# A change to a kernel

A Trainium2 kernel in Tile for eight cores. Each change is traced through the code before it is run; then its result is given, and at the end why.

## The inputs

From the reference program:

~~~python
D_MODEL = 1024
BATCH = 1
SEQ = 256
DEPTH = 2
DN_HEADS = 8
DN_DK = 128
DN_DV = 128
DN_CONV = 4
DN_CHUNK = 64
SB_HEADS = 8
SB_DH = 64
SB_BLOCK = 128
D_FF = 3584
N_EXPERTS = 8
TOP_K = 2
MOE_BLOCK = 128
EPS = 1e-6
N_DENSE = (DEPTH + 1) // 2
N_MOE = DEPTH // 2
N_BRANCH = 2
DN_QK = DN_HEADS * DN_DK
DN_V = DN_HEADS * DN_DV
SB_W = SB_HEADS * SB_DH
_WIDTHS = (2 * DN_QK + DN_V, DN_V, DN_HEADS, DN_HEADS, SB_W, SB_W, SB_W, N_BRANCH * D_MODEL)
IN_COLS = sum(_WIDTHS)
SPLIT_AT = tuple(int(s) for s in np.cumsum(_WIDTHS)[:-1])
kernel_name = "hybrid_deltanet_stickbreaking_moe_adaln"
_drawn_inputs = setup_float32
def setup_float32(seed: int = 0) -> dict:
    key = jax.random.key(0)
    ks = jax.random.split(key, 26)
    f32 = jnp.float32
    def nrm(k, shape, scale):
        return jax.random.normal(k, shape, f32) * scale
    L = DEPTH
    dt = jnp.exp(jax.random.uniform(ks[9], (L, DN_HEADS), f32, math.log(1e-3), math.log(1e-1)))
    return {
        "x": nrm(ks[0], (BATCH, SEQ, D_MODEL), 1.0),
        "c": nrm(ks[1], (BATCH, D_MODEL), 1.0),
        "ada_w": nrm(ks[2], (L, D_MODEL, 6 * D_MODEL), 0.5 * D_MODEL ** -0.5),
        "ada_b": nrm(ks[3], (L, 6 * D_MODEL), 0.02),
        "norm_mix": 1.0 + nrm(ks[4], (L, D_MODEL), 0.05),
        "norm_ffn": 1.0 + nrm(ks[5], (L, D_MODEL), 0.05),
        "w_in": nrm(ks[6], (L, D_MODEL, IN_COLS), D_MODEL ** -0.5),
        "conv_w": nrm(ks[7], (L, DN_CONV, 2 * DN_QK + DN_V), DN_CONV ** -0.5),
        "dn_a_log": jnp.log(jax.random.uniform(ks[8], (L, DN_HEADS), f32, 1.0, 16.0)),
        "dn_dt_bias": dt + jnp.log(-jnp.expm1(-dt)),
        "dn_out_norm": 1.0 + nrm(ks[10], (L, DN_DV), 0.05),
        "w_up_dn": nrm(ks[11], (L, DN_V, D_MODEL), DN_V ** -0.5),
        "w_up_sb": nrm(ks[12], (L, SB_W, D_MODEL), SB_W ** -0.5),
        "w_out": nrm(ks[13], (L, D_MODEL, D_MODEL), D_MODEL ** -0.5),
        "ffn_w1": nrm(ks[14], (N_DENSE, D_MODEL, D_FF), D_MODEL ** -0.5),
        "ffn_w3": nrm(ks[15], (N_DENSE, D_MODEL, D_FF), D_MODEL ** -0.5),
        "ffn_w2": nrm(ks[16], (N_DENSE, D_FF, D_MODEL), D_FF ** -0.5),
        "router_w": nrm(ks[17], (N_MOE, D_MODEL, N_EXPERTS), D_MODEL ** -0.5),
        "router_b": nrm(ks[18], (N_MOE, N_EXPERTS), 0.01),
        "moe_w1": nrm(ks[19], (N_MOE, N_EXPERTS, D_MODEL, D_FF), D_MODEL ** -0.5),
        "moe_w3": nrm(ks[20], (N_MOE, N_EXPERTS, D_MODEL, D_FF), D_MODEL ** -0.5),
        "moe_w2": nrm(ks[21], (N_MOE, N_EXPERTS, D_FF, D_MODEL), D_FF ** -0.5),
        "final_norm": 1.0 + nrm(ks[22], (D_MODEL,), 0.05),
    }
def setup_float32(seed=0):
    import zlib
    import numpy as np
    out = dict(_drawn_inputs(seed))
    spreads = {}
    factors = {'norm_mix': 2.989, 'dn_out_norm': 5.083, 'router_b': 32.734, 'norm_ffn': 4.529}
    for name, (base, spread) in spreads.items():
        noise = np.random.default_rng([zlib.crc32(name.encode()), seed]).standard_normal(out[name].shape)
        drawn = base * np.exp(spread * noise) if base else spread * noise
        out[name] = __import__('jax').numpy.asarray(drawn.astype(out[name].dtype))
    for name, factor in factors.items():
        out[name] = (out[name] * factor).astype(out[name].dtype)
    return out
def setup_inputs():
    return {k: jnp.asarray(v).astype(jnp.bfloat16) for k, v in setup_float32(0).items()}
~~~

## The kernel

This version passes the check below. Parts that the changes do not touch are left out, as marked.

~~~python
import numpy as np
import concourse.bass as bass
from concourse import mybir
ALL = ("core_a", "core_b", "hbm")
F32 = mybir.dt.float32
F16 = mybir.dt.float16
BF = mybir.dt.bfloat16
ALU = mybir.AluOpType
AF = mybir.ActivationFunctionType
AX = mybir.AxisListType
GROUPS = [list(range(8))]
EPS = 1e-6
LN_SET = "natural_log_exp_and_others"
SILU_SET = "silu_and_others"
NW = 962
C_K, C_Q, C_V, C_SV, C_BA, C_SQ, C_Z, C_GD, C_GS = 0, 128, 256, 384, 448, 450, 578, 706, 834
def input_shard_spec():
    return {
        "c": (None, ALL),
        "ada_w": (None, ALL, None),
        "norm_ffn": (None, ALL),
        "final_norm": (ALL,),
# ... lines 23 to 52 left out
T_ID, T_TRIU, T_TRILS, T_TRIUS, T_CAPQ, T_CAPLT, T_CAPL, T_IOTA, T_LV0 = range(9)
N_TAB = 15
def kernel(tc, ins, outs):
    nc = tc.nc
    pid = nc.partition_id()
    table = nc.inline_tensor(_tables())
    DEP = lambda cls: mybir.DependencyInfo(cls, mybir.DependencyReason.DATA)
    NOSYNC, SYNC = mybir.DependencyClass.NoSync, mybir.DependencyClass.Sync
    sb = tc.sbuf_pool(name="sb", bufs=1)
    sbw = tc.sbuf_pool(name="sbw", bufs=1)
    bigp = tc.sbuf_pool(name="big", bufs=1)
    psp = tc.psum_pool(name="psp", bufs=1)
    with sb as sb, sbw as sbw, bigp as big, psp as psp:
        rot = {"banks": list(range(8)), "i": 0}
        def bank(b, dt=F32):
            return psp.tile([128, 512 if dt == F32 else 1024], dt, name=f"ps{b}", tag=f"ps{b}")
        def ps(dt=F32):
            rot["i"] += 1
            return bank(rot["banks"][rot["i"] % len(rot["banks"])], dt)
        def S(shape, dt, name, tag=None):
            return sb.tile(shape, dt, name=name, tag=tag or name)
        CH = 8192
        A0, A1 = 14 * CH, 20 * CH
        reg = {"next": A0, "off": {}, "on": True}
        SZ = {F32: 4, F16: 2, BF: 2}
        def WO(shape, dt, name, tag=None, bufs=1):
            return sbw.tile(shape, dt, name=name, tag=tag or name, bufs=bufs)
        def RX(shape, name):
            t = sbw.tile([128, 8 * 258], F16, name=name, tag="rx", bufs=3)
            return t[0:shape[0], 0:8 * shape[2]].rearrange("p (r f) -> p r f", r=8)
        def W(shape, dt, name, bufs=1):
            if not reg["on"]:
                return WO(shape, dt, name)
            if name == "X" and name not in reg["off"]:
                reg["off"]["X"] = reg["next"]
                reg["next"] += 3072
            if name not in reg["off"]:
                size = (int(np.prod(shape[1:])) * SZ[dt] + 31) // 32 * 32
                reg["off"][name] = reg["next"]
                reg["next"] += size * bufs
                assert reg["next"] <= A1, (name, reg["next"] - A1)
            return big.tile(shape, dt, name=name, tag="A_" + name, offset=reg["off"][name], bufs=bufs)
        phase = {"pre": None, "insts": []}
        def act_phase(set_name):
            pre = nc.scalar.preload_act_table_set(set_name)
            for i in phase["insts"]:
                tc.add_manual_dep(pre.ins, i.ins.name, DEP(NOSYNC), reason="table order")
            phase["pre"], phase["insts"] = pre, []
        def act(out, in_, func, **kw):
            i = nc.scalar.activation(out, in_, func, **kw)
            if phase["pre"] is not None:
                tc.add_manual_dep(i.ins, phase["pre"].ins.name, DEP(NOSYNC), reason="table order")
            phase["insts"].append(i)
            return i
        act_phase(LN_SET)
        def bt(shape, dt, name, off):
            return big.tile(shape, dt, name=name, offset=off)
        w_in = [big.tile([128, 8, NW], BF, name=f"w_in{l}", tag="w_in", offset=12 * CH, bufs=1) for l in range(1)]
        f1 = bt([128, 8, 448], BF, "f1", 6 * CH)
        f3 = bt([128, 8, 448], BF, "f3", 6 * CH + 7168)
        f2 = bt([112, 4, 1024], BF, "f2", 6 * CH + 14336)
        ada = [bt([128, 6144], BF, "ada0", 9 * CH), bt([128, 6144], BF, "ada1", 9 * CH + 12288)]
        tab = S([128, N_TAB, 128], F16, "tab")
        tsrc = table[:].rearrange("p (n f) -> p n f", f=128)
        nc.scalar.dma_start(out=tab[:, 0:2, :], in_=tsrc[:, 0:2, :])
        cT = S([128, 1], BF, "cT")
        nc.sync.dma_start(out=cT[:], in_=ins["c"][:, :].rearrange("o p -> p o"))
        nc.sync.dma_start(out=ada[0][:, 0:2048], in_=ins["ada_w"][0, :, 0:2048])
        xf = big.tile([128, 2, 1024], BF, name="xf", offset=A0)
        reg["next"] += 4096
        nc.sync.dma_start(out=xf[:], in_=ins["x"][0].rearrange("(t p) d -> p t d", p=128))
        V_AB, V_CW, V_NM, V_NF, V_FN, V_ON, V_ABA, V_NMA = 0, 12, 36, 38, 40, 41, 43, 59
        NV = 67
        vrow = S([NV, 128], BF, "vrow")
        nc.scalar.dma_start(out=vrow[V_ABA:V_ABA + 16, :], in_=ins["ada_b"][0, 0:2048].rearrange("(r c) -> r c", c=128))
        nc.scalar.dma_start(out=vrow[V_NMA:V_NMA + 8, :], in_=ins["norm_mix"][0].rearrange("(r c) -> r c", c=128))
        nc.scalar.dma_start(out=vrow[12:36, :], in_=ins["conv_w"].rearrange("l i (s c) -> (l i s) c", s=3)[:, bass.ds(pid * 128, 128)])
        nc.scalar.dma_start(out=vrow[0:12, :], in_=ins["ada_b"].rearrange("l (s c) -> (l s) c", s=6)[:, bass.ds(pid * 128, 128)])
        nc.scalar.dma_start(out=vrow[36:38, :], in_=ins["norm_mix"][:, bass.ds(pid * 128, 128)])
        nc.scalar.dma_start(out=vrow[38:40, :], in_=ins["norm_ffn"][:, :])
        nc.scalar.dma_start(out=vrow[40:41, :], in_=ins["final_norm"][:].unsqueeze(0))
        nc.scalar.dma_start(out=vrow[41:43, :], in_=ins["dn_out_norm"][:, :])
        alog = S([128, 2], BF, "alog")
        nc.scalar.dma_start(out=alog[:], in_=ins["dn_a_log"][:, :].rearrange("l o -> o l").broadcast_to([128, 2]))
        dtb = S([128, 2], BF, "dtb")
        nc.scalar.dma_start(out=dtb[:], in_=ins["dn_dt_bias"][:, :].rearrange("l o -> o l").broadcast_to([128, 2]))
        xb = S([128, 2, 128], BF, "xb")
        nc.scalar.dma_start(out=xb[:], in_=ins["x"][0].rearrange("(t p) d -> p t d", p=128)[:, :, bass.ds(pid * 128, 128)])
        nc.scalar.dma_start(out=tab[:, 2:N_TAB, :], in_=tsrc[:, 2:N_TAB, :])
        rbb = S([128, 8], BF, "rbb")
        nc.scalar.dma_start(out=rbb[:], in_=ins["router_b"][:, :].broadcast_to([128, 8]))
        rw = S([128, 8], BF, "rw")
        nc.scalar.dma_start(out=rw[:], in_=ins["router_w"][0])
        wba = [S([128, 8, 16], BF, f"wba{l}", "wba") for l in range(1)]
        def load_w_in(l):
            src = ins["w_in"][l].rearrange("(k p) c -> p k c", p=128)
            if l:
                w_in.append(big.tile([128, 8, NW], BF, name=f"w_in{l}", tag="w_in", offset=12 * CH, bufs=1))
            t = w_in[l]
            o = pid * 128
            for dst, base in ((C_K, 1024), (C_Q, 0), (C_V, 2048)):
                nc.sync.dma_start(out=t[:, :, dst:dst + 128], in_=src[:, :, bass.ds(o + base, 128)])
            wb = wba[0] if l == 0 else S([128, 8, 16], BF, "wba1", "wba")
            nc.sync.dma_start(out=wb[:], in_=src[:, :, 4096:4112])
            h = pid * 64
            for dst, base in ((C_SV, 4112 + 1024), (C_SQ, 4112), (C_SQ + 64, 4112 + 512)):
                nc.sync.dma_start(out=t[:, :, dst:dst + 64], in_=src[:, :, bass.ds(h + base, 64)])
            for dst, base in ((C_Z, 3072), (C_GD, 5648), (C_GS, 6672)):
                nc.sync.dma_start(out=t[:, :, dst:dst + 128], in_=src[:, :, bass.ds(o + base, 128)])
            nc.vector.tensor_copy(t[:, :, C_BA:C_BA + 2], wb[:].rearrange("p k (a h) -> p k a h", a=2)[:, :, :, bass.ds(pid, 1)].rearrange("p k a h -> p k (a h)"))
        load_w_in(0)
        nc.sync.dma_start(out=ada[0][:, 2048:6144], in_=ins["ada_w"][0, :, 2048:6144])
        wud, wus, wo = [], [], []
        def load_up(l):
            a = S([128, 8, 128], BF, f"wud{l}", "wud")
            nc.sync.dma_start(out=a[:], in_=ins["w_up_dn"][l].rearrange("(k p) c -> p k c", p=128))
            b = S([64, 8, 128], BF, f"wus{l}", "wus")
            nc.sync.dma_start(out=b[:], in_=ins["w_up_sb"][l].rearrange("(k p) c -> p k c", p=64))
            c = S([128, 8, 128], BF, f"wo{l}", "wo")
            nc.sync.dma_start(out=c[:], in_=ins["w_out"][l].rearrange("(k p) c -> p k c", p=128))
            wud.append(a), wus.append(b), wo.append(c)
        load_up(0)
        nc.sync.dma_start(out=ada[1][:], in_=ins["ada_w"][1])
        nc.sync.dma_start(out=f1[:], in_=ins["ffn_w1"][0].rearrange("(k p) c -> p k c", p=128))
        nc.sync.dma_start(out=f3[:], in_=ins["ffn_w3"][0].rearrange("(k p) c -> p k c", p=128))
        nc.sync.dma_start(out=f2[:], in_=ins["ffn_w2"][0].rearrange("(k p) c -> p k c", p=112))
        def load_moe():
            for i in range(7):
                for j, (lst, nm) in enumerate(((m1, "moe_w1"), (m3, "moe_w3"))):
                    t = bt([128, 8, 512], BF, f"{nm}_{i}", (2 * i + j) * CH)
                    nc.sync.dma_start(out=t[:], in_=ins[nm][0, 0].rearrange("(k p) c -> p k c", p=128)[:, :, i * 512:(i + 1) * 512])
                    lst.append(t)
        def load_w2(i):
            t = bt([128, 4, 1024], BF, f"moe_w2_{i}", (14 + i if i < 6 else 0) * CH)
            nc.sync.dma_start(out=t[:], in_=ins["moe_w2"][0, 0].rearrange("(k p) c -> p k c", p=128)[:, i * 4:(i + 1) * 4, :])
            m2.append(t)
        m1, m3, m2 = [], [], []
        T = lambda n: tab[:, n, :]
        id16 = T(T_ID)
        idbf = S([128, 128], BF, "idbf")
# ... lines 193 to 195 left out
        triu = S([128, 128], F32, "triu")
        nc.vector.tensor_copy(triu[:], T(T_TRIU))
        trils = S([128, 128], F32, "trils")
        nc.vector.tensor_copy(trils[:], T(T_TRILS))
        ones32 = S([128, 128], F32, "ones32")
        nc.vector.memset(ones32[:], 1.0)
        onesbf = S([128, 128], BF, "onesbf")
# ... lines 203 to 205 left out
        nc.vector.memset(epsc[:, 1:2], EPS * 128.0)
        mhalf = S([128, 2], F32, "mhalf")
        nc.vector.memset(mhalf[:], -0.5)
        pv = ps(BF)
        nc.tensor.transpose(pv[:, 0:NV], vrow[:], idbf[0:NV, 0:NV])
        vec = S([128, NV], F32, "vec")
        nc.vector.tensor_copy(vec[:], pv[:, 0:NV])
        sumw = S([128, 2, 3], F32, "sumw")
# ... lines 214 to 218 left out
        def build_diag(l):
            for i in range(12):
                nc.vector.tensor_scalar(diag[l][:, i, :], idbf[:], vec[:, V_CW + 12 * l + i:V_CW + 12 * l + i + 1], None, op0=ALU.mult)
        px = ps(BF)
        for t in range(2):
            nc.tensor.transpose(px[:, 128 * t:128 * t + 128], xb[:, t, :], idbf[:])
        xs = S([128, 256], F32, "xs")
        nc.vector.tensor_copy(xs[:], px[:, 0:256])
        cact = S([128, 2], F16, "cact")
        c32 = S([128, 1], F32, "c32")
        cc_ = S([128, 1], F32, "cc_")
# ... lines 230 to 237 left out
        def bcast(out, in_, pattern, kind="repeat"):
            with tc.collective(replica_groups=GROUPS, shared_outs=[out], sems=1) as cc:
                inc = cc.remote_dma_broadcast_einops(out, in_, remote_sem=cc.sems[0], **{kind: pattern})
                cc.wait_inc(cc.sems[0], inc, acquire=[out])
# ... lines 242 to 258 left out
        wsc = S([128, 4], F32, "wsc")
        def make_wsc(l, which):
            nrm = V_NM + l if which == 0 else V_NF + l
            s = 1 if which == 0 else 4
            nc.vector.scalar_tensor_tensor(wsc[:, 2 * l + which:2 * l + which + 1], mods[l][:, s:s + 1], 1.0, vec[:, nrm:nrm + 1], op0=ALU.add, op1=ALU.mult)
# ... lines 264 to 267 left out
        pad = ps()
        for j in range(2):
            for r in range(8):
                o = 2 * (8 * j + r)
                nc.tensor.matmul(pad[:, o:o + 2], ada[0][:, j * 1024 + r * 128:j * 1024 + r * 128 + 128], cact[:], start=True, stop=True)
        snda = S([128, 16], F32, "snda")
        nc.vector.reduce_sum(snda[:], pad[:, 0:32].rearrange("p (n e) -> p n e", e=2), axis=AX.X)
        rcva = S([128, 8, 16], F32, "rcva")
        bcast(rcva[:], snda[:], "R p f -> S p R f")
        ssq = S([128, 2], F32, "ssq")
        for t in range(2):
            junk = W([128, 1024], BF, "X")
            act(junk[:], xf[:, t, :], AF.Square, accum_out=ssq[:, t:t + 1])
        reda = S([128, 16], F32, "reda")
        nc.vector.reduce_sum(reda[:], rcva[:].rearrange("p r n -> p n r"), axis=AX.X)
        nc.vector.tensor_tensor(reda[:], reda[:], vec[:, V_ABA:V_ABA + 16], ALU.add)
        wsa = S([128, 8], F32, "wsa")
        nc.vector.scalar_tensor_tensor(wsa[:], reda[:, 8:16], 1.0, vec[:, V_NMA:V_NMA + 8], op0=ALU.add, op1=ALU.mult)
        ha0 = sbw.tile([128, 8 * 258], F16, name="ha0", tag="rx", bufs=3)[:].rearrange("p (r f) -> p r f", r=8)
        hl0 = sbw.tile([128, 8 * 258], F16, name="hl0", tag="rx", bufs=3)[:].rearrange("p (r f) -> p r f", r=8)
        nc.vector.tensor_copy(ha0[:, :, 256:257].rearrange("p r o -> p (r o)"), reda[:, 0:8])
        for k in range(8):
# ... lines 290 to 292 left out
            else:
                act(ha0[:, k, 0:256], xk_, AF.Copy, scale=wsa[:, k:k + 1])
            nc.vector.scalar_tensor_tensor(hl0[:, k, 0:256], xk_, wsa[:, k:k + 1], ha0[:, k, 0:256], op0=ALU.mult, op1=ALU.subtract)
        def stats_part(n_extra=0, extra=None):
            sq = WO([128, 256], F32, "dg")
            act(sq[:], xs[:], AF.Square)
            p = ps()
            for t in range(2):
                nc.tensor.matmul(p[:, t:t + 1], sq[:, 128 * t:128 * t + 128], ones32[:, 0:1], start=True, stop=True)
            if extra:
                extra(p)
            st = WO([128, 2 + n_extra], F32, f"sts{n_extra}")
            nc.vector.tensor_copy(st[:], p[:, 0:2 + n_extra])
            sa = WO([128, 8, 2 + n_extra], F32, f"sta{n_extra}")
            return st, sa
        def bcast2(out, in_, sa, st):
            with tc.collective(replica_groups=GROUPS, shared_outs=[out, sa], sems=2) as cc:
                i0 = cc.remote_dma_broadcast_einops(out, in_, remote_sem=cc.sems[0], repeat="R p f -> S p R f")
                i1 = cc.remote_dma_broadcast_einops(sa, st, remote_sem=cc.sems[1], repeat="R p f -> S p R f")
                cc.wait_inc(cc.sems[1], i1, acquire=[sa])
                cc.wait_inc(cc.sems[0], i0, acquire=[out])
        def stats_sum(sa, n):
            red = WO([128, n], F32, f"str{n}")
            nc.vector.reduce_sum(red[:], sa[:].rearrange("p r n -> p n r"), axis=AX.X)
            return red
        def send_h(l, which):
            pay = WO([128, 258], F16, "pay")
            i = 2 * l + which
            nc.vector.tensor_scalar(pay[:, 0:256], xs[:], wsc[:, i:i + 1], None, op0=ALU.mult)
            s = 0 if which == 0 else 3
            nc.vector.tensor_copy(pay[:, 256:258], mods[l][:, s:s + 1].to_broadcast([128, 2]))
            st, sa = stats_part()
            ha = RX([128, 8, 258], "ha")
            bcast2(ha[:], pay[:], sa[:], st[:])
            return ha, stats_sum(sa, 2)
        def mk_rb(red):
            p = ps()
            for t in range(2):
                nc.tensor.matmul(p[:, 128 * t:128 * t + 128], red[:, t:t + 1].to_broadcast([128, 128]), id32[:], start=True, stop=True)
            rb = WO([128, 256], F32, "rb")
            act(rb[:], p[:, 0:256], AF.Ln, scale=1.0 / 1024, bias=epsc[:, 0:1])
            act(rb[:], rb[:], AF.Exp, scale=-0.5)
            return rb
        def weave(main, fill, have):
            debt = 0.0
            for gap in main:
                if isinstance(gap, str):
                    while gap not in have:
                        next(fill)
                    continue
                debt += gap or 0.0
                while debt > 0:
                    try:
                        debt -= next(fill) or 0.0
                    except StopIteration:
                        break
            for _ in fill:
                pass
        def rotator(banks):
            st = {"i": -1}
            def nxt(dt=F32):
                st["i"] += 1
                return bank(banks[st["i"] % len(banks)], dt)
            return nxt
        def mixer(l, hook=None):
# ... lines 358 to 361 left out
                ha, red = send_h(l, 0)
                hl = None
            rb = mk_rb(red)
            w = w_in[l]
            psm, psf = rotator(range(8)), rotator([4, 5, 6, 7])
            def proj(c0, n, alloc):
                p = alloc()
                for k in range(8):
                    nc.tensor.matmul(p[0:n, 0:257], w[:, k, c0:c0 + n], ha[:, k, 0:257], start=(k == 0), stop=(k == 7 and hl is None))
                    yield 0.14
                    if hl is not None:
                        nc.tensor.matmul(p[0:n, 0:256], w[:, k, c0:c0 + n], hl[:, k, 0:256], start=False, stop=(k == 7))
                        yield 0.14
                return p
            def run(g):
                try:
                    while True:
                        next(g)
                except StopIteration as e:
                    return e.value
            def conv_pre(p, s):
                P = W([128, 260], F16, f"P{s}")
                sh = W([128, 1], F32, f"shw{s}")
                nc.vector.tensor_tensor(P[:, 3:259], p[:, 0:256], rb[:], ALU.mult)
                nc.vector.tensor_scalar(P[:, 0:3], p[:, 256:257].to_broadcast([128, 3]), -1.0, None, op0=ALU.mult)
                nc.vector.tensor_tensor(sh[:], p[:, 256:257], sumw[:, l, s:s + 1], ALU.mult)
                return P, sh
            def conv_mm(P, s):
                p2 = psm()
                for i in range(4):
                    nc.tensor.matmul(p2[:, 0:256], diag[l][:, 3 * i + s, :], P[:, i:i + 256], start=(i == 0), stop=(i == 3))
                return p2
            def sig(dst, src):
                act(dst, src, AF.Exp, scale=-1.0)
                act(dst, dst, AF.Ln, bias=1.0)
                act(dst, dst, AF.Exp, scale=-1.0)
            def conv_post(p2, sh, nm, dt):
                xc = W([128, 256], F32, "xc" + nm)
                nc.vector.tensor_scalar(xc[:], p2[:, 0:256], sh[:, 0:1], -40.0, op0=ALU.add, op1=ALU.max)
                sg = W([128, 256], F32, "sg" + nm)
                sig(sg[:], xc[:])
                o = W([128, 256], dt, nm + "S")
                nc.vector.tensor_tensor(o[:], xc[:], sg[:], ALU.mult)
                return o
            pba = run(proj(C_SV, 66, psm))
            pk = run(proj(C_K, 128, psm))
            t66 = W([66, 256], F32, "sgv")
            nc.vector.tensor_tensor(t66[:], pba[0:66, 0:256], rb[0:66, :], ALU.mult)
            shb_ = W([66, 1], F32, "shb_")
            nc.vector.tensor_copy(shb_[:], pba[0:66, 256:257])
            act(t66[:], t66[:], AF.Identity, bias=shb_[:, 0:1])
            Pk, shk = conv_pre(pk, 1)
            pt = psm()
            for t in range(2):
                nc.tensor.transpose(pt[:, 66 * t:66 * t + 66], t66[:, 128 * t:128 * t + 128], id32[0:66, 0:66])
# ... lines 417 to 434 left out
            E = W([128, 8], F32, "E")
# ... lines 436 to 446 left out
            G = W([128, 2], F32, "G")
            nc.vector.tensor_copy(G[:], pGB[:, 256:258])
            X = W([128, 2, 128], F32, "X")
# ... lines 450 to 458 left out
            D = X
# ... lines 460 to 465 left out
            LT = W([128, 2, 128], F16, "LT")
            nc.vector.tensor_tensor(LT[:].rearrange("p t f -> p (t f)"), pkk[:, 0:256], D[:].rearrange("p t f -> p (t f)"), ALU.mult)
            LTm = W([128, 7, 2, 128], F16, "LTm")
            def mask(lv, eng):
                eng.tensor_tensor(LTm[:, lv], LT[:], T(T_LV0 + lv).unsqueeze(1).broadcast_to([128, 2, 128]), ALU.mult)
# ... lines 471 to 480 left out
            def main():
                for lv in range(7):
# ... lines 483 to 485 left out
                    A = W([128, 2, 128], F16, "A")
# ... lines 487 to 503 left out
                    for t in range(2):
                        TU = W([128, 2, 128], F16, f"TU{t}", 2)
# ... lines 506 to 549 left out
                ot = W([128, 256], F32, "kS")
                nc.vector.tensor_tensor(ot[:], po[:, 0:256], out["zs"][:], ALU.mult)
                oT = W([128, 256], F16, "oT")
                nc.vector.tensor_tensor(oT[:], ot[:], ro[:], ALU.mult)
                yield 0.2
                oa = RX([128, 8, 256], "oa")
                bcast(oa[:], oT[:], "R p f -> S p R f")
                out["oa"] = oa
            gz = W([128, 3, 256], F32, "gz")
            sgz = W([128, 3, 256], F32, "sgz")
            def gate_pre(j, p):
                shz = W([128, 1], F32, f"shz{j}")
                nc.vector.tensor_copy(shz[:], p[:, 256:257])
                nc.vector.tensor_tensor(gz[:, j, :], p[:, 0:256], rb[:], ALU.mult)
                nc.vector.tensor_scalar(gz[:, j, :], gz[:, j, :], shz[:, 0:1], -40.0, op0=ALU.add, op1=ALU.max)
            def fill():
# ... lines 566 to 607 left out
                QK = W([128, 2, 128], F16, "QK")
# ... lines 609 to 699 left out
            md = W([128, 256], F32, "xck")
            nc.vector.tensor_tensor(md[:], sgz[:, 1, :], pyd[:, 0:256], ALU.mult)
            mm = W([128, 256], F16, "vS")
            nc.vector.tensor_tensor(mm[:], md[:], out["ms"][:], ALU.add)
            ma = RX([128, 8, 256], "ma")
            bcast(ma[:], mm[:], "R p f -> S p R f")
            pw = ps()
            for k in range(8):
                nc.tensor.matmul(pw[:, 0:256], wo[l][:, k, :], ma[:, k, :], start=(k == 0), stop=(k == 7))
            nc.vector.scalar_tensor_tensor(xs[:], pw[:, 0:256], mods[l][:, 2:3], xs[:], op0=ALU.mult, op1=ALU.add)
        def reduce_scatter(part, l):
            rcv = RX([128, 8, 256], "rcv")
            bcast(rcv[:], part[:], "R p S f -> S p R f", "rearrange")
            p = ps()
            for r in range(8):
                nc.tensor.matmul(p[:, 0:256], id16, rcv[:, r, :], start=(r == 0), stop=(r == 7))
            nc.vector.scalar_tensor_tensor(xs[:], p[:, 0:256], mods[l][:, 5:6], xs[:], op0=ALU.mult, op1=ALU.add)
        def ffn():
# ... lines 718 to 739 left out
            for d in range(0, 8, 2):
# ... lines 741 to 744 left out
                if d % 4 == 0:
                    nc.vector.tensor_copy(part[:, d:d + 2, :].rearrange("p a f -> p (a f)"), p[:])
                else:
                    act(part[:, d:d + 2, :].rearrange("p a f -> p (a f)"), p[:], AF.Copy)
            reduce_scatter(part, 0)
        def moe(sh2_all):
            reg["on"] = False
            rw32 = WO([128, 8], F32, "rw32")
            nc.vector.tensor_copy(rw32[:], rw[:])
# ... lines 754 to 764 left out
            def extra(p):
                for t in range(2):
                    nc.tensor.matmul(p[:, 2 + 8 * t:10 + 8 * t], hr[:, 128 * t:128 * t + 128], rw32[:], start=True, stop=True)
                rws = WO([128, 8], F32, "rws")
                nc.vector.tensor_scalar(rws[:], rw32[:], mods[1][:, 3:4], None, op0=ALU.mult)
                nc.tensor.matmul(p[:, 18:26], ones32[:], rws[:], start=True, stop=True)
            st, sa = stats_part(24, extra)
            bcast2(hBx, hb[:], sa[:], st[:])
            red = stats_sum(sa, 26)
            rinv = WO([128, 2], F32, "rinv")
            act(rinv[:], red[:, 0:2], AF.Ln, scale=1.0 / 1024, bias=epsc[:, 0:1])
            act(rinv[:], rinv[:], AF.Exp, scale=-0.5)
# ... lines 777 to 827 left out
            hs = sbw.tile([128, 8 * 258], BF, name="hs", tag="rx", bufs=3)[:, 0:2048].rearrange("p (r f) -> p r f", r=8)
# ... lines 829 to 850 left out
            shp = nc.tensor.shape_register(0)
            nc.tensor.move_shape([shp], [[(1, nreg)]])
            hids = {}
            def w2_mm(i):
                for d in range(8):
                    nc.tensor.matmul(po[d // 2][:, 256 * (d % 2):256 * (d % 2) + 256].shape_from_register(shp), m2[i // 4][:, i % 4, 128 * d:128 * d + 128], hids[i][:].shape_from_register(shp), start=(i == 0 and d % 2 == 0), stop=(i == 27 and d % 2 == 1))
            for i in range(28):
                p = pp2[i % 3]
                for j, mw in enumerate((m1, m3)):
                    for k in range(8):
                        nc.tensor.matmul(p[:, 256 * j:256 * j + 256].shape_from_register(shp), mw[i // 4][:, k, 128 * (i % 4):128 * (i % 4) + 128], hs[:, k, :].shape_from_register(shp), start=(k == 0), stop=(k == 7))
                g1 = WO([128, 256], F32, "mg1")
                act(g1[:], p[:, 0:256], AF.Silu)
                hd = sb.tile([128, 256], BF, name=f"mhid{i % 4}", tag=f"mhid{i % 4}")
                nc.vector.tensor_tensor(hd[:], g1[:], p[:, 256:512], ALU.mult)
                hids[i] = hd
                if i == 4:
                    load_w2(6)
                if i >= 2:
                    w2_mm(i - 2)
            w2_mm(26)
            w2_mm(27)
            rot["banks"] = [4, 5, 6, 7]
            part = bt([128, 8, 256], F16, "partm", 2 * CH)
            oe = bt([128, 8, 256], F16, "oe", 3 * CH)
# ... lines 876 to 927 left out
        def hook0(alloc):
            yield from ada_part([(0, s) for s in range(2, 6)] + [(1, s) for s in range(6)], "b", alloc)
            make_wsc(0, 1)
            make_wsc(1, 0)
            make_wsc(1, 1)
        mixer(0, hook0)
        load_w_in(1)
        load_up(1)
        ffn()
        act_phase(LN_SET)
        load_moe()
        mixer(1)
        for i in range(6):
            load_w2(i)
        sh2_all = S([128, 8, 1], F32, "sh2a")
        shs = S([128, 1], F32, "shs")
        nc.vector.tensor_copy(shs[:], mods[1][:, 3:4])
# ... lines 945 to 948 left out
~~~

## The check

Each version is built for the chip and then run in the instruction-level simulator with its race detector on. The run must end, and the outputs must be finite and agree with the reference within bounds. A version can fail by a data race, a semaphore race, a deadlock, NaN or inf, wrong values, a read of memory that it has not written, or a refusal by the build. The simulator fills memory that was never written with NaN and refuses most reads of bytes that still belong to an earlier tile. Tile gives a tile its slot at its first write; tiles of one tag take their slots in the order in which the code first writes them, while other ready work may be reordered; a deadlock over slots is found when the kernel is built. The race detector takes semaphore waits and drains, with what follows from them, as order. Queue order serves between TensorE's matmuls and transposes, except in the row-tile case below; on another engine it does not order a compute instruction's write after an earlier compute instruction's read, whatever the distance. It also counts as data races, when nothing orders them, two engines on one PSUM bank and 32-partition quadrant, reads included; two matmuls from different row tiles of one tiling mode into one bank and quadrant; and two Pool instructions in which different Q7 cores both read or both write the same 16 partitions, the cores being counted from each operand's start partition. A wait on an engine's compute instruction covers its earlier compute instructions. Most reads of SBUF or PSUM bytes last written under another tensor's name are refused, padding included.

## Change 1, to the kernel above

~~~diff
--- before.py
+++ after.py
@@ -62,7 +62,7 @@
     sbw = tc.sbuf_pool(name="sbw", bufs=1)
     bigp = tc.sbuf_pool(name="big", bufs=1)
     psp = tc.psum_pool(name="psp", bufs=1)
-    with sb as sb, sbw as sbw, bigp as big, psp as psp:
+    with sb as sb, sbw as sbw, bigp as big, psp as psp, tc.manual_schedule(engines={mybir.EngineType.SP}):
         rot = {"banks": list(range(8)), "i": 0}
         def bank(b, dt=F32):
             return psp.tile([128, 512 if dt == F32 else 1024], dt, name=f"ps{b}", tag=f"ps{b}")
@@ -112,81 +112,99 @@
         f3 = bt([128, 8, 448], BF, "f3", 6 * CH + 7168)
         f2 = bt([112, 4, 1024], BF, "f2", 6 * CH + 14336)
         ada = [bt([128, 6144], BF, "ada0", 9 * CH), bt([128, 6144], BF, "ada1", 9 * CH + 12288)]
+        def ld(out, in_, gate=None):
+            i = nc.sync.dma_start(out=out, in_=in_)
+            if gate is not None:
+                tc.add_manual_dep(i.ins, gate.ins.name, DEP(SYNC), reason="paced load")
+            return i
         tab = S([128, N_TAB, 128], F16, "tab")
         tsrc = table[:].rearrange("p (n f) -> p n f", f=128)
         nc.scalar.dma_start(out=tab[:, 0:2, :], in_=tsrc[:, 0:2, :])
         cT = S([128, 1], BF, "cT")
-        nc.sync.dma_start(out=cT[:], in_=ins["c"][:, :].rearrange("o p -> p o"))
-        nc.sync.dma_start(out=ada[0][:, 0:2048], in_=ins["ada_w"][0, :, 0:2048])
+        ld(cT[:], ins["c"][:, :].rearrange("o p -> p o"))
+        ld(ada[0][:, 0:2048], ins["ada_w"][0, :, 0:2048])
         xf = big.tile([128, 2, 1024], BF, name="xf", offset=A0)
         reg["next"] += 4096
-        nc.sync.dma_start(out=xf[:], in_=ins["x"][0].rearrange("(t p) d -> p t d", p=128))
-        V_AB, V_CW, V_NM, V_NF, V_FN, V_ON, V_ABA, V_NMA = 0, 12, 36, 38, 40, 41, 43, 59
-        NV = 67
+        ld(xf[:], ins["x"][0].rearrange("(t p) d -> p t d", p=128))
+        V_AB, V_CW, V_NM, V_NF, V_FN, V_ON = 0, 12, 36, 38, 40, 41
+        NV = 43
+        vrowa = S([24, 128], BF, "vrowa")
+        nc.scalar.dma_start(out=vrowa[0:16, :], in_=ins["ada_b"][0, 0:2048].rearrange("(r c) -> r c", c=128))
+        nc.scalar.dma_start(out=vrowa[16:24, :], in_=ins["norm_mix"][0].rearrange("(r c) -> r c", c=128))
         vrow = S([NV, 128], BF, "vrow")
-        nc.scalar.dma_start(out=vrow[V_ABA:V_ABA + 16, :], in_=ins["ada_b"][0, 0:2048].rearrange("(r c) -> r c", c=128))
-        nc.scalar.dma_start(out=vrow[V_NMA:V_NMA + 8, :], in_=ins["norm_mix"][0].rearrange("(r c) -> r c", c=128))
-        nc.scalar.dma_start(out=vrow[12:36, :], in_=ins["conv_w"].rearrange("l i (s c) -> (l i s) c", s=3)[:, bass.ds(pid * 128, 128)])
-        nc.scalar.dma_start(out=vrow[0:12, :], in_=ins["ada_b"].rearrange("l (s c) -> (l s) c", s=6)[:, bass.ds(pid * 128, 128)])
-        nc.scalar.dma_start(out=vrow[36:38, :], in_=ins["norm_mix"][:, bass.ds(pid * 128, 128)])
-        nc.scalar.dma_start(out=vrow[38:40, :], in_=ins["norm_ffn"][:, :])
-        nc.scalar.dma_start(out=vrow[40:41, :], in_=ins["final_norm"][:].unsqueeze(0))
-        nc.scalar.dma_start(out=vrow[41:43, :], in_=ins["dn_out_norm"][:, :])
+        nc.gpsimd.dma_start(out=vrow[12:36, :], in_=ins["conv_w"].rearrange("l i (s c) -> (l i s) c", s=3)[:, bass.ds(pid * 128, 128)])
+        nc.gpsimd.dma_start(out=vrow[0:12, :], in_=ins["ada_b"].rearrange("l (s c) -> (l s) c", s=6)[:, bass.ds(pid * 128, 128)])
+        nc.gpsimd.dma_start(out=vrow[36:38, :], in_=ins["norm_mix"][:, bass.ds(pid * 128, 128)])
+        nc.gpsimd.dma_start(out=vrow[38:40, :], in_=ins["norm_ffn"][:, :])
+        nc.gpsimd.dma_start(out=vrow[40:41, :], in_=ins["final_norm"][:].unsqueeze(0))
+        nc.gpsimd.dma_start(out=vrow[41:43, :], in_=ins["dn_out_norm"][:, :])
         alog = S([128, 2], BF, "alog")
-        nc.scalar.dma_start(out=alog[:], in_=ins["dn_a_log"][:, :].rearrange("l o -> o l").broadcast_to([128, 2]))
+        nc.gpsimd.dma_start(out=alog[:], in_=ins["dn_a_log"][:, :].rearrange("l o -> o l").broadcast_to([128, 2]))
         dtb = S([128, 2], BF, "dtb")
-        nc.scalar.dma_start(out=dtb[:], in_=ins["dn_dt_bias"][:, :].rearrange("l o -> o l").broadcast_to([128, 2]))
-        xb = S([128, 2, 128], BF, "xb")
-        nc.scalar.dma_start(out=xb[:], in_=ins["x"][0].rearrange("(t p) d -> p t d", p=128)[:, :, bass.ds(pid * 128, 128)])
-        nc.scalar.dma_start(out=tab[:, 2:N_TAB, :], in_=tsrc[:, 2:N_TAB, :])
-        rbb = S([128, 8], BF, "rbb")
-        nc.scalar.dma_start(out=rbb[:], in_=ins["router_b"][:, :].broadcast_to([128, 8]))
-        rw = S([128, 8], BF, "rw")
-        nc.scalar.dma_start(out=rw[:], in_=ins["router_w"][0])
-        wba = [S([128, 8, 16], BF, f"wba{l}", "wba") for l in range(1)]
-        def load_w_in(l):
+        nc.gpsimd.dma_start(out=dtb[:], in_=ins["dn_dt_bias"][:, :].rearrange("l o -> o l").broadcast_to([128, 2]))
+        def w_in_dmas(l, gate=None):
             src = ins["w_in"][l].rearrange("(k p) c -> p k c", p=128)
             if l:
                 w_in.append(big.tile([128, 8, NW], BF, name=f"w_in{l}", tag="w_in", offset=12 * CH, bufs=1))
             t = w_in[l]
-            o = pid * 128
-            for dst, base in ((C_K, 1024), (C_Q, 0), (C_V, 2048)):
-                nc.sync.dma_start(out=t[:, :, dst:dst + 128], in_=src[:, :, bass.ds(o + base, 128)])
-            wb = wba[0] if l == 0 else S([128, 8, 16], BF, "wba1", "wba")
-            nc.sync.dma_start(out=wb[:], in_=src[:, :, 4096:4112])
-            h = pid * 64
-            for dst, base in ((C_SV, 4112 + 1024), (C_SQ, 4112), (C_SQ + 64, 4112 + 512)):
-                nc.sync.dma_start(out=t[:, :, dst:dst + 64], in_=src[:, :, bass.ds(h + base, 64)])
-            for dst, base in ((C_Z, 3072), (C_GD, 5648), (C_GS, 6672)):
-                nc.sync.dma_start(out=t[:, :, dst:dst + 128], in_=src[:, :, bass.ds(o + base, 128)])
-            nc.vector.tensor_copy(t[:, :, C_BA:C_BA + 2], wb[:].rearrange("p k (a h) -> p k a h", a=2)[:, :, :, bass.ds(pid, 1)].rearrange("p k a h -> p k (a h)"))
-        load_w_in(0)
-        nc.sync.dma_start(out=ada[0][:, 2048:6144], in_=ins["ada_w"][0, :, 2048:6144])
+            wb = S([128, 8, 16], BF, f"wba{l}", "wba")
+            o, h = pid * 128, pid * 64
+            seq = [(C_K, 128, o + 1024), None, (C_SV, 64, h + 4112 + 1024), (C_Q, 128, o), (C_V, 128, o + 2048),
+                   (C_SQ, 64, h + 4112), (C_SQ + 64, 64, h + 4112 + 512), (C_Z, 128, o + 3072),
+                   (C_GD, 128, o + 5648), (C_GS, 128, o + 6672)]
+            def one(e):
+                def go(gate=None):
+                    if e is None:
+                        ld(wb[:], src[:, :, 4096:4112], gate)
+                        nc.gpsimd.tensor_copy(t[:, :, C_BA:C_BA + 2], wb[:].rearrange("p k (a h) -> p k a h", a=2)[:, :, :, bass.ds(pid, 1)].rearrange("p k a h -> p k (a h)"))
+                    else:
+                        ld(t[:, :, e[0]:e[0] + e[1]], src[:, :, bass.ds(e[2], e[1])], gate)
+                return go
+            return [one(e) for e in seq]
         wud, wus, wo = [], [], []
-        def load_up(l):
-            a = S([128, 8, 128], BF, f"wud{l}", "wud")
-            nc.sync.dma_start(out=a[:], in_=ins["w_up_dn"][l].rearrange("(k p) c -> p k c", p=128))
-            b = S([64, 8, 128], BF, f"wus{l}", "wus")
-            nc.sync.dma_start(out=b[:], in_=ins["w_up_sb"][l].rearrange("(k p) c -> p k c", p=64))
-            c = S([128, 8, 128], BF, f"wo{l}", "wo")
-            nc.sync.dma_start(out=c[:], in_=ins["w_out"][l].rearrange("(k p) c -> p k c", p=128))
-            wud.append(a), wus.append(b), wo.append(c)
-        load_up(0)
-        nc.sync.dma_start(out=ada[1][:], in_=ins["ada_w"][1])
-        nc.sync.dma_start(out=f1[:], in_=ins["ffn_w1"][0].rearrange("(k p) c -> p k c", p=128))
-        nc.sync.dma_start(out=f3[:], in_=ins["ffn_w3"][0].rearrange("(k p) c -> p k c", p=128))
-        nc.sync.dma_start(out=f2[:], in_=ins["ffn_w2"][0].rearrange("(k p) c -> p k c", p=112))
-        def load_moe():
+        def up_dmas(l):
+            def a(gate=None):
+                t = S([128, 8, 128], BF, f"wud{l}", "wud")
+                ld(t[:], ins["w_up_dn"][l].rearrange("(k p) c -> p k c", p=128), gate)
+                wud.append(t)
+            def b(gate=None):
+                t = S([64, 8, 128], BF, f"wus{l}", "wus")
+                ld(t[:], ins["w_up_sb"][l].rearrange("(k p) c -> p k c", p=64), gate)
+                wus.append(t)
+            def c(gate=None):
+                t = S([128, 8, 128], BF, f"wo{l}", "wo")
+                ld(t[:], ins["w_out"][l].rearrange("(k p) c -> p k c", p=128), gate)
+                wo.append(t)
+            return [b, a, c]
+        m1, m3, m2 = [], [], []
+        def moe_dmas():
+            r = []
             for i in range(7):
                 for j, (lst, nm) in enumerate(((m1, "moe_w1"), (m3, "moe_w3"))):
-                    t = bt([128, 8, 512], BF, f"{nm}_{i}", (2 * i + j) * CH)
-                    nc.sync.dma_start(out=t[:], in_=ins[nm][0, 0].rearrange("(k p) c -> p k c", p=128)[:, :, i * 512:(i + 1) * 512])
-                    lst.append(t)
-        def load_w2(i):
-            t = bt([128, 4, 1024], BF, f"moe_w2_{i}", (14 + i if i < 6 else 0) * CH)
-            nc.sync.dma_start(out=t[:], in_=ins["moe_w2"][0, 0].rearrange("(k p) c -> p k c", p=128)[:, i * 4:(i + 1) * 4, :])
-            m2.append(t)
-        m1, m3, m2 = [], [], []
+                    for h in range(2):
+                        def go(gate=None, i=i, j=j, lst=lst, nm=nm, h=h):
+                            if h == 0:
+                                lst.append(bt([128, 8, 512], BF, f"{nm}_{i}", (2 * i + j) * CH))
+                            ld(lst[i][:, 4 * h:4 * h + 4, :], ins[nm][0, 0].rearrange("(k p) c -> p k c", p=128)[:, 4 * h:4 * h + 4, i * 512:(i + 1) * 512], gate)
+                        r.append(go)
+            return r
+        def w2_dmas():
+            r = []
+            for i in range(7):
+                for h in range(2):
+                    def go(gate=None, i=i, h=h):
+                        if h == 0:
+                            m2.append(bt([128, 4, 1024], BF, f"moe_w2_{i}", (14 + i if i < 6 else 0) * CH))
+                        ld(m2[i][:, 2 * h:2 * h + 2, :], ins["moe_w2"][0, 0].rearrange("(k p) c -> p k c", p=128)[:, i * 4 + 2 * h:i * 4 + 2 * h + 2, :], gate)
+                    r.append(go)
+            return r
+        bulk = []
+        def pump(n, gate=None):
+            for _ in range(min(n, len(bulk))):
+                bulk.pop(0)(gate)
+        w0 = w_in_dmas(0)
+        for g in w0[:3]:
+            g()
         T = lambda n: tab[:, n, :]
         id16 = T(T_ID)
         idbf = S([128, 128], BF, "idbf")
@@ -196,7 +214,6 @@
         triu = S([128, 128], F32, "triu")
         nc.vector.tensor_copy(triu[:], T(T_TRIU))
         trils = S([128, 128], F32, "trils")
-        nc.vector.tensor_copy(trils[:], T(T_TRILS))
         ones32 = S([128, 128], F32, "ones32")
         nc.vector.memset(ones32[:], 1.0)
         onesbf = S([128, 128], BF, "onesbf")
@@ -206,6 +223,10 @@
         nc.vector.memset(epsc[:, 1:2], EPS * 128.0)
         mhalf = S([128, 2], F32, "mhalf")
         nc.vector.memset(mhalf[:], -0.5)
+        pva = ps(BF)
+        nc.tensor.transpose(pva[:, 0:24], vrowa[:], idbf[0:24, 0:24])
+        veca = S([128, 24], F32, "veca")
+        nc.vector.tensor_copy(veca[:], pva[:, 0:24])
         pv = ps(BF)
         nc.tensor.transpose(pv[:, 0:NV], vrow[:], idbf[0:NV, 0:NV])
         vec = S([128, NV], F32, "vec")
@@ -219,11 +240,10 @@
         def build_diag(l):
             for i in range(12):
                 nc.vector.tensor_scalar(diag[l][:, i, :], idbf[:], vec[:, V_CW + 12 * l + i:V_CW + 12 * l + i + 1], None, op0=ALU.mult)
-        px = ps(BF)
-        for t in range(2):
-            nc.tensor.transpose(px[:, 128 * t:128 * t + 128], xb[:, t, :], idbf[:])
+        xb = S([128, 2, 128], BF, "xb")
+        rbb = S([128, 8], BF, "rbb")
+        rw = S([128, 8], BF, "rw")
         xs = S([128, 256], F32, "xs")
-        nc.vector.tensor_copy(xs[:], px[:, 0:256])
         cact = S([128, 2], F16, "cact")
         c32 = S([128, 1], F32, "c32")
         cc_ = S([128, 1], F32, "cc_")
@@ -271,18 +291,35 @@
                 o = 2 * (8 * j + r)
                 nc.tensor.matmul(pad[:, o:o + 2], ada[0][:, j * 1024 + r * 128:j * 1024 + r * 128 + 128], cact[:], start=True, stop=True)
         snda = S([128, 16], F32, "snda")
-        nc.vector.reduce_sum(snda[:], pad[:, 0:32].rearrange("p (n e) -> p n e", e=2), axis=AX.X)
+        g_snda = nc.vector.reduce_sum(snda[:], pad[:, 0:32].rearrange("p (n e) -> p n e", e=2), axis=AX.X)
         rcva = S([128, 8, 16], F32, "rcva")
         bcast(rcva[:], snda[:], "R p f -> S p R f")
+        ld(tab[:, 2:N_TAB, :], tsrc[:, 2:N_TAB, :], g_snda)
+        for g in w0[3:5]:
+            g(g_snda)
+        nc.gpsimd.tensor_copy(trils[:], T(T_TRILS))
+        ld(xb[:], ins["x"][0].rearrange("(t p) d -> p t d", p=128)[:, :, bass.ds(pid * 128, 128)], g_snda)
+        for g in w0[5:]:
+            g(g_snda)
+        ld(ada[0][:, 2048:6144], ins["ada_w"][0, :, 2048:6144], g_snda)
+        ld(ada[1][:], ins["ada_w"][1], g_snda)
+        ld(rbb[:], ins["router_b"][:, :].broadcast_to([128, 8]))
+        ld(rw[:], ins["router_w"][0])
+        for g in up_dmas(0):
+            g()
+        ld(f1[:], ins["ffn_w1"][0].rearrange("(k p) c -> p k c", p=128))
+        ld(f3[:], ins["ffn_w3"][0].rearrange("(k p) c -> p k c", p=128))
+        ld(f2[:], ins["ffn_w2"][0].rearrange("(k p) c -> p k c", p=112))
+        bulk += moe_dmas()
         ssq = S([128, 2], F32, "ssq")
         for t in range(2):
             junk = W([128, 1024], BF, "X")
             act(junk[:], xf[:, t, :], AF.Square, accum_out=ssq[:, t:t + 1])
         reda = S([128, 16], F32, "reda")
         nc.vector.reduce_sum(reda[:], rcva[:].rearrange("p r n -> p n r"), axis=AX.X)
-        nc.vector.tensor_tensor(reda[:], reda[:], vec[:, V_ABA:V_ABA + 16], ALU.add)
+        nc.vector.tensor_tensor(reda[:], reda[:], veca[:, 0:16], ALU.add)
         wsa = S([128, 8], F32, "wsa")
-        nc.vector.scalar_tensor_tensor(wsa[:], reda[:, 8:16], 1.0, vec[:, V_NMA:V_NMA + 8], op0=ALU.add, op1=ALU.mult)
+        nc.vector.scalar_tensor_tensor(wsa[:], reda[:, 8:16], 1.0, veca[:, 16:24], op0=ALU.add, op1=ALU.mult)
         ha0 = sbw.tile([128, 8 * 258], F16, name="ha0", tag="rx", bufs=3)[:].rearrange("p (r f) -> p r f", r=8)
         hl0 = sbw.tile([128, 8 * 258], F16, name="hl0", tag="rx", bufs=3)[:].rearrange("p (r f) -> p r f", r=8)
         nc.vector.tensor_copy(ha0[:, :, 256:257].rearrange("p r o -> p (r o)"), reda[:, 0:8])
@@ -293,6 +330,7 @@
             else:
                 act(ha0[:, k, 0:256], xk_, AF.Copy, scale=wsa[:, k:k + 1])
             nc.vector.scalar_tensor_tensor(hl0[:, k, 0:256], xk_, wsa[:, k:k + 1], ha0[:, k, 0:256], op0=ALU.mult, op1=ALU.subtract)
+        gates = {}
         def stats_part(n_extra=0, extra=None):
             sq = WO([128, 256], F32, "dg")
             act(sq[:], xs[:], AF.Square)
@@ -302,7 +340,7 @@
             if extra:
                 extra(p)
             st = WO([128, 2 + n_extra], F32, f"sts{n_extra}")
-            nc.vector.tensor_copy(st[:], p[:, 0:2 + n_extra])
+            gates["st"] = nc.vector.tensor_copy(st[:], p[:, 0:2 + n_extra])
             sa = WO([128, 8, 2 + n_extra], F32, f"sta{n_extra}")
             return st, sa
         def bcast2(out, in_, sa, st):
@@ -324,6 +362,7 @@
             st, sa = stats_part()
             ha = RX([128, 8, 258], "ha")
             bcast2(ha[:], pay[:], sa[:], st[:])
+            paced(l, which)
             return ha, stats_sum(sa, 2)
         def mk_rb(red):
             p = ps()
@@ -333,6 +372,16 @@
             act(rb[:], p[:, 0:256], AF.Ln, scale=1.0 / 1024, bias=epsc[:, 0:1])
             act(rb[:], rb[:], AF.Exp, scale=-0.5)
             return rb
+        def paced(l, which):
+            g = gates["st"]
+            if (l, which) == (0, 1):
+                bulk[0:0] = w_in_dmas(1)
+                pump(10, g)
+                pump(1, g)
+            elif (l, which) == (1, 0):
+                for f in up_dmas(1):
+                    f(g)
+                pump(12, g)
         def weave(main, fill, have):
             debt = 0.0
             for gap in main:
@@ -362,6 +411,11 @@
                 ha, red = send_h(l, 0)
                 hl = None
             rb = mk_rb(red)
+            if l == 0:
+                px = ps(BF)
+                for t in range(2):
+                    nc.tensor.transpose(px[:, 128 * t:128 * t + 128], xb[:, t, :], idbf[:])
+                nc.vector.tensor_copy(xs[:], px[:, 0:256])
             w = w_in[l]
             psm, psf = rotator(range(8)), rotator([4, 5, 6, 7])
             def proj(c0, n, alloc):
@@ -403,14 +457,14 @@
                 o = W([128, 256], dt, nm + "S")
                 nc.vector.tensor_tensor(o[:], xc[:], sg[:], ALU.mult)
                 return o
+            pk = run(proj(C_K, 128, psm))
             pba = run(proj(C_SV, 66, psm))
-            pk = run(proj(C_K, 128, psm))
+            Pk, shk = conv_pre(pk, 1)
             t66 = W([66, 256], F32, "sgv")
             nc.vector.tensor_tensor(t66[:], pba[0:66, 0:256], rb[0:66, :], ALU.mult)
             shb_ = W([66, 1], F32, "shb_")
             nc.vector.tensor_copy(shb_[:], pba[0:66, 256:257])
             act(t66[:], t66[:], AF.Identity, bias=shb_[:, 0:1])
-            Pk, shk = conv_pre(pk, 1)
             pt = psm()
             for t in range(2):
                 nc.tensor.transpose(pt[:, 66 * t:66 * t + 66], t66[:, 128 * t:128 * t + 128], id32[0:66, 0:66])
@@ -550,10 +604,11 @@
                 ot = W([128, 256], F32, "kS")
                 nc.vector.tensor_tensor(ot[:], po[:, 0:256], out["zs"][:], ALU.mult)
                 oT = W([128, 256], F16, "oT")
-                nc.vector.tensor_tensor(oT[:], ot[:], ro[:], ALU.mult)
+                g = nc.vector.tensor_tensor(oT[:], ot[:], ro[:], ALU.mult)
                 yield 0.2
                 oa = RX([128, 8, 256], "oa")
                 bcast(oa[:], oT[:], "R p f -> S p R f")
+                pump(1, g)
                 out["oa"] = oa
             gz = W([128, 3, 256], F32, "gz")
             sgz = W([128, 3, 256], F32, "sgz")
@@ -700,9 +755,10 @@
             md = W([128, 256], F32, "xck")
             nc.vector.tensor_tensor(md[:], sgz[:, 1, :], pyd[:, 0:256], ALU.mult)
             mm = W([128, 256], F16, "vS")
-            nc.vector.tensor_tensor(mm[:], md[:], out["ms"][:], ALU.add)
+            g = nc.vector.tensor_tensor(mm[:], md[:], out["ms"][:], ALU.add)
             ma = RX([128, 8, 256], "ma")
             bcast(ma[:], mm[:], "R p f -> S p R f")
+            pump(1, g)
             pw = ps()
             for k in range(8):
                 nc.tensor.matmul(pw[:, 0:256], wo[l][:, k, :], ma[:, k, :], start=(k == 0), stop=(k == 7))
@@ -745,8 +801,9 @@
                 if d % 4 == 0:
                     nc.vector.tensor_copy(part[:, d:d + 2, :].rearrange("p a f -> p (a f)"), p[:])
                 else:
-                    act(part[:, d:d + 2, :].rearrange("p a f -> p (a f)"), p[:], AF.Copy)
+                    gp = act(part[:, d:d + 2, :].rearrange("p a f -> p (a f)"), p[:], AF.Copy)
             reduce_scatter(part, 0)
+            pump(1, gp)
         def moe(sh2_all):
             reg["on"] = False
             rw32 = WO([128, 8], F32, "rw32")
@@ -770,6 +827,10 @@
                 nc.tensor.matmul(p[:, 18:26], ones32[:], rws[:], start=True, stop=True)
             st, sa = stats_part(24, extra)
             bcast2(hBx, hb[:], sa[:], st[:])
+            w2b = w2_dmas()
+            bulk[0:0] = w2b[0:4]
+            bulk.extend(w2b[4:12])
+            pump(len(bulk), gates["st"])
             red = stats_sum(sa, 26)
             rinv = WO([128, 2], F32, "rinv")
             act(rinv[:], red[:, 0:2], AF.Ln, scale=1.0 / 1024, bias=epsc[:, 0:1])
@@ -851,9 +912,11 @@
             shp = nc.tensor.shape_register(0)
             nc.tensor.move_shape([shp], [[(1, nreg)]])
             hids = {}
+            LAG = 12
+            hq = [S([128, 4, 256], BF, f"hq{i}", t) for i, t in enumerate(("wud", "wus", "wo"))]
             def w2_mm(i):
                 for d in range(8):
-                    nc.tensor.matmul(po[d // 2][:, 256 * (d % 2):256 * (d % 2) + 256].shape_from_register(shp), m2[i // 4][:, i % 4, 128 * d:128 * d + 128], hids[i][:].shape_from_register(shp), start=(i == 0 and d % 2 == 0), stop=(i == 27 and d % 2 == 1))
+                    nc.tensor.matmul(po[d // 2][:, 256 * (d % 2):256 * (d % 2) + 256].shape_from_register(shp), m2[i // 4][:, i % 4, 128 * d:128 * d + 128], hids[i].shape_from_register(shp), start=(i == 0 and d % 2 == 0), stop=(i == 27 and d % 2 == 1))
             for i in range(28):
                 p = pp2[i % 3]
                 for j, mw in enumerate((m1, m3)):
@@ -861,15 +924,19 @@
                         nc.tensor.matmul(p[:, 256 * j:256 * j + 256].shape_from_register(shp), mw[i // 4][:, k, 128 * (i % 4):128 * (i % 4) + 128], hs[:, k, :].shape_from_register(shp), start=(k == 0), stop=(k == 7))
                 g1 = WO([128, 256], F32, "mg1")
                 act(g1[:], p[:, 0:256], AF.Silu)
-                hd = sb.tile([128, 256], BF, name=f"mhid{i % 4}", tag=f"mhid{i % 4}")
-                nc.vector.tensor_tensor(hd[:], g1[:], p[:, 256:512], ALU.mult)
+                if i % 16 < 12:
+                    hd = hq[i % 16 // 4][:, i % 4, :]
+                else:
+                    hd = sb.tile([128, 256], BF, name=f"mhid{i % 4}", tag=f"mhid{i % 4}")[:]
+                nc.vector.tensor_tensor(hd, g1[:], p[:, 256:512], ALU.mult)
                 hids[i] = hd
                 if i == 4:
-                    load_w2(6)
-                if i >= 2:
-                    w2_mm(i - 2)
-            w2_mm(26)
-            w2_mm(27)
+                    for g in w2b[12:]:
+                        g()
+                if i >= LAG:
+                    w2_mm(i - LAG)
+            for i in range(28 - LAG, 28):
+                w2_mm(i)
             rot["banks"] = [4, 5, 6, 7]
             part = bt([128, 8, 256], F16, "partm", 2 * CH)
             oe = bt([128, 8, 256], F16, "oe", 3 * CH)
@@ -931,14 +998,9 @@
             make_wsc(1, 0)
             make_wsc(1, 1)
         mixer(0, hook0)
-        load_w_in(1)
-        load_up(1)
         ffn()
         act_phase(LN_SET)
-        load_moe()
         mixer(1)
-        for i in range(6):
-            load_w2(i)
         sh2_all = S([128, 8, 1], F32, "sh2a")
         shs = S([128, 1], F32, "shs")
         nc.vector.tensor_copy(shs[:], mods[1][:, 3:4])
~~~

### Trace

1. Hunks in order.
 - `tc.manual_schedule(engines={SP})`: SP issues in written order.
 - `ld` with an optional SYNC gate. `vrow` shrinks to 43 rows; `vrowa` [24,128] is new. `vrow`, `alog` and `dtb` loads go to gpsimd. The `w_in`, `up`, MoE and w2 loads become closures, with a `bulk` list and `pump`.
 - `trils` copy moves to gpsimd, behind a later `tab[:, 2:]` load. `pva`/`veca` are new.
 - `xb`, `rbb`, `rw` load later; the `px`/`xs` block moves into `mixer(0)`.
 - Loads after `bcast(rcva)` gated by `g_snda`; `veca` feeds `reda` and `wsa`.
 - `paced`; swap of `pk` and `pba`; `pump(1, ...)` at `oT`, at `mm` and after the FFN scatter; a full pump in `moe`.
 - `LAG = 12`, `hq0..2` on tags wud, wus, wo; old loads at the bottom dropped.

2. Gate direction. Existing code calls `add_manual_dep(i.ins, phase["pre"].ins.name, ...)` to put an activation after its preload, so the first argument waits for the second. `ld` passes the DMA first and the gate second, so the load waits for the vector or ScalarE instruction. The class is SYNC, so a semaphore carries it.

3. Can the first SP gate wait on itself? `g_snda` reads `pad`, whose matmuls read `ada[0][:, 0:2048]` and `cact`. The ada slice is the second `ld`, ungated; `cact` comes from `c` through partly left out lines. The gated loads are later on SP. Nothing printed before `g_snda` reads `tab[:, 2:]`: `id16` and `triu` use tables 0 and 1, from the scalar queue. No cycle closes here.

4. `vrowa`. Rows 0:16 and 16:24 are both written; the transpose reads 24 rows with `idbf[0:24, 0:24]` and writes 24 BF columns, an even count at unit step, so the paired-slot rule of the Trainium skill's PSUM page is kept. `veca[:, 0:16]` and `[:, 16:24]` match the old 43..58 and 59..66. `vrow` rows: 0-11, 12-35, 36-37, 38-39, 40, 41-42, which is all 43. No NaN enters `vec`.

5. Pool operands. `nc.gpsimd.tensor_copy` reads `wb` or `tab` and writes `t` or `trils`, all SBUF. All start at partition 0, so each Q7 core stays on its own 16 partitions. For `w_in` the ten closures are K, BA, SV, Q, V, SQ, SQ+64, Z, GD, GS. The first three run early, `w0[3:5]` and `w0[5:]` the rest. `proj(C_SV, 66)` reads 384..449: SV writes 384..447, Pool writes 448..449. Complete. `trils` is written after its table load in the text, before the mixer.

6. Is `xs` read before its moved write? `stats_part` reads it, reached in the printed lines through `send_h` or `moe`; the first mixer takes `ha0` and `ssq` instead (lines 358 to 361 are left out). `xb` is loaded on SP before `mixer(0)`, and the transposes and copy precede the `pw` update of `xs`. `trils`, `rbb` and `rw` are likewise loaded before their printed readers.

7. Banks. `pva` takes the rotation place that `px` had, so `pad` keeps its bank; the later `px` shifts subsequent `ps()` calls by one. A held bank reached by this would be a slot question. `px` is released by its copy into `xs`, and the mixer's projections that follow come from `psm`, starting at bank 0, and `psf`. With `pk` first, bank 0 is `pk` and bank 1 is `pba`; both are evacuated directly, and `pt` gets bank 2 as before. The moe accumulators use named banks. Printed lines show no tile held across a reuse.

8. Load order, run by hand. `bulk` starts with 28 half loads. In `mixer(0)`, `oT` pops #0 and `mm` pops #1, both halves of `moe_w1_0` at 0..8191. The `(0, 1)` pace inserts ten w_in(1) closures, pops ten, then one: #2, `moe_w3_0` first half at 8192. After the FFN, #3 finishes it. At `(1, 0)`: three up loads, then twelve: #4..#15, i=1..3, bytes 16384..65535. `mixer(1)` pops #16 and #17, `moe_w1_4` at 65536..73727. The pump in `moe` runs w2 halves 0..3, #18..#27, w2 halves 4..11. `lst[i]` is appended at h=0 immediately before its h=1 use.

9. Does an in-order SP DMA wait for bytes whose readers need a later SP DMA? `w_in1` needs `w_in0` released: its reads are in `mixer(0)`. `wud1` etc. need layer 0's reads, also done. #12..#17 overlap `f1`, `f3`, `f2` (49152..71679), read in `ffn` before `mixer(1)`. #18 on overlaps `ada` (9*CH and up) and `w_in1` (12*CH, 15392 bytes); #24..#27 at 12*CH and 13*CH come only after `mixer(1)` has read `w_in1`. The w2 tiles at 14..19 CH replace `xf` and `W` tiles, whose readers are in the mixers or in `ffn`. Every wait points backwards in the text.

10. One place remains: an FFN temporary in 0..16383 would now meet a live `moe_w1_0` or `moe_w3_0`. The lines of `ffn` that place its tiles are left out, so no fault is charged. Only #0..#3, those 16 KiB, are loaded before the FFN ends. Whether `ffn` calls `send_h(0, 1)` is left out too; `send_h` serves both values of `which`.

11. `gp` and names. In `ffn` d runs 0, 2, 4, 6; d=2 and d=6 take the `act` branch, so `gp` is bound. `gates["st"]` is set by `stats_part` before `paced` reads it. `paced` is defined after `send_h` but before any call.

12. The `hq` ring. `hq` is 4*256*2 = 2048 bytes per partition, the same as `wud`, `wus` (64 rows in use) and `wo`; `hq` uses 128 rows of a padded slot. First write order per tag is layer 0, layer 1, hq; layer 1 is last read in `mixer(1)`. i=0..11 fill `hq0..2`, i=12..15 the four `mhid` tiles, i=16..27 the `hq` slots again. At i=16 the write to `hq0[0]` follows `w2_mm(0)`, emitted at i=12; at i=27 the write to `hq2[3]` follows `w2_mm(11)`, emitted at i=23. Tile tracks that write after read. Each product writes all 256 columns before a matmul reads them.

13. w2 and accumulation. `w2_mm` runs 0..15 in the loop and 16..27 after it, in order, so `start` at i=0 and `stop` at 27 still bracket each bank. `m2[6]` is loaded at i=4, over `moe_w1_0`, whose matmuls i=0..3 are earlier. It is appended before `w2_mm(24)`. `partm` at 2*CH and `oe` at 3*CH lie over `moe_w1_1` and `moe_w3_1`, finished at i=7, and clear of `m2[6]`.

14. Weighing. The riskiest new access is the in-order SP stream into shared `big` offsets. The printed order `pump(len(bulk), gates["st"])`, after both mixers, closes it for `w_in1` and the W region; only the FFN's unseen offsets leave a doubt, as a build deadlock. The `hq` ring closes by LAG 12 against a period of 16. The forecast is that the version passes.

Verdict before the run: it passes the check (chance of passing: 81 in 100).

### Result

The version passed the check.

## Why change 1 passed

A near version read memory that it had not written, or went out of bounds:

~~~text
concourse.bass_interp.WorkerFailure: Worker process crashed during simulation: 1 (exit code 1), 2 (exit code 1), 3 (exit code 1), 4 (exit code 1), 5 (exit code 1), 6 (exit code 1), 7 (exit code 1), 8 (exit code 1)
Worker 1 raised RuntimeError: Attempt to read data for sbuf tensor tab_123 (id: 12) accessed memory that's uninitialized
(The other workers' errors are in this exception's `raised`, and on stderr.)
~~~

From that version to this one:

~~~diff
--- before.py
+++ after.py
@@ -215,5 +215,4 @@
         nc.vector.tensor_copy(triu[:], T(T_TRIU))
         trils = S([128, 128], F32, "trils")
-        nc.vector.tensor_copy(trils[:], T(T_TRILS))
         ones32 = S([128, 128], F32, "ones32")
         nc.vector.memset(ones32[:], 1.0)
@@ -299,4 +298,5 @@
         for g in w0[3:5]:
             g(g_snda)
+        nc.gpsimd.tensor_copy(trils[:], T(T_TRILS))
         ld(xb[:], ins["x"][0].rearrange("(t p) d -> p t d", p=128)[:, :, bass.ds(pid * 128, 128)], g_snda)
         for g in w0[5:]:
~~~

A place easily broken is the moved table load. Change 1 takes `tab[:, 2:N_TAB, :]` off the scalar queue and loads it with `ld(tab[:, 2:N_TAB, :], tsrc[:, 2:N_TAB, :], g_snda)`, well below the early constants. `T_TRILS` is table 2, so any reader of it must now stand below that load. The early loads bring only tables 0 and 1, which serve `T_ID` and `T_TRIU`.

The near version kept `nc.vector.tensor_copy(trils[:], T(T_TRILS))` in its old place, above the load. Tile records a read's dependency on writes already traced. The load came later in the code, so the copy had no write of table 2 to wait for, and the load had to follow the copy. The run stopped with `tab_123` "uninitialized". The message does not name the reading instruction, but the two versions differ only in this copy, which makes it the reader.

Here `nc.gpsimd.tensor_copy(trils[:], T(T_TRILS))` stands after the load, so it waits for the data. Both operands are SBUF, which Pool may access. The deciding rule, that Tile follows the traced order of accesses, comes from how Tile tracks dependencies and is borne out by the message.

On a chip. No chip run of this version is shown, and a pass in the simulator leaves that open.

The trace in hindsight. Steps 3 and 5 decided it: nothing printed reads tables from 2 up before `g_snda`, and `trils` is written "after its table load in the text". Step 14 ranked the SP stream above this, though the near version failed at `trils`.

Step 7 is false in "`pva` takes the rotation place that `px` had": `pva` takes the place of the old `pv`, and `pv` takes that of `px`. The number of `ps()` calls before `pad` is unchanged, so its bank stays.

Step 1 says too much in "Loads after `bcast(rcva)` gated by `g_snda`": the loads of `rbb`, `rw`, `up_dmas(0)`, `f1`, `f3` and `f2` there have no gate. Step 9 is false for `xf` in "whose readers are in the mixers": its printed reader, the `AF.Square` activation, stands before `mixer(0)`. That is earlier still, so the conclusion of step 9 is not harmed.

The pass settles the doubt of steps 10 and 14 about FFN offsets and a build deadlock. Steps 6, 7, 8, 9 and 10 leaned partly on left-out lines of `mixer`, `main` or `ffn`.

To carry over. When a load is moved down the code of a Tile kernel, find every reader of the slice it fills and check that each stands below the load, since a read traced earlier gets no wait on it.
